# A change to a kernel

A Trainium2 kernel in raw Bass. Each change is traced through the code before it is run; then its result is given, and at the end why.

## The inputs

From the reference program:

~~~python
D_MODEL = 1024
BATCH = 1
SEQ = 128
DEPTH = 1
DEC_BATCH = 1
DEC_SEQ = 1024
PAST_LEN = 128
GRID_W = 64
D_MIX = D_MODEL
N_HEADS_A = 4
HEAD_DIM_A = 64
V_DIM_A = 2 * HEAD_DIM_A
D_ATTN = N_HEADS_A * V_DIM_A
D_RG = D_MIX - D_ATTN
RG_BLOCKS = 8
RG_BLOCK_W = D_RG // RG_BLOCKS
RG_C = 8.0
CONV_W = 4
CONV_PAD_LEFT = 2
D_FF = 2816
N_MOD = 9
D_IN = 3 * D_ATTN + 2 * D_RG
ROPE_BASE = 10000.0
QBLOCK = 128
EPS = 1e-6
kernel_name = 'hymba_diffattn_rglru_macaron_dit_step'
_drawn_inputs = setup_inputs
def setup_inputs(seed: int = 0) -> dict:
    key = jax.random.key(seed)
    ks = jax.random.split(key, 32)
    f32 = jnp.float32
    nrm = lambda kk, shape, s: jax.random.normal(kk, shape, f32) * s
    a0 = jax.random.uniform(ks[24], (DEPTH, 2, D_RG), f32, 0.9, 0.999)
    return {
        'x_prompt': nrm(ks[0], (BATCH, SEQ, D_MODEL), 1.0),
        'x_sample': nrm(ks[1], (DEC_BATCH, DEC_SEQ, D_MODEL), 1.0),
        'cache_attn_k': nrm(ks[2], (DEC_BATCH, DEPTH, PAST_LEN, N_HEADS_A, 2 * HEAD_DIM_A), 1.0),
        'cache_attn_v': nrm(ks[3], (DEC_BATCH, DEPTH, PAST_LEN, N_HEADS_A, V_DIM_A), 1.0),
        'state_rglru': nrm(ks[4], (DEC_BATCH, DEPTH, 2, D_RG), 0.5),
        'c': nrm(ks[5], (DEC_BATCH, D_MODEL), 1.0),
        'c_ctx': nrm(ks[6], (D_MODEL,), 1.0),
        'norm_g': 1.0 + nrm(ks[7], (DEPTH, 3, D_MODEL), 0.01),
        'w_mod': nrm(ks[8], (DEPTH, D_MODEL, N_MOD * D_MODEL), D_MODEL ** -0.5),
        'b_mod': nrm(ks[9], (DEPTH, N_MOD * D_MODEL), 0.01),
        'ffn_w_gate': nrm(ks[10], (DEPTH, 2, D_MODEL, D_FF), D_MODEL ** -0.5),
        'ffn_w_up': nrm(ks[11], (DEPTH, 2, D_MODEL, D_FF), D_MODEL ** -0.5),
        'ffn_w_down': nrm(ks[12], (DEPTH, 2, D_FF, D_MODEL), D_FF ** -0.5),
        'w_in': nrm(ks[13], (DEPTH, D_MODEL, D_IN), D_MODEL ** -0.5),
        'w_out': nrm(ks[14], (DEPTH, D_MIX, D_MODEL), D_MIX ** -0.5),
        'diff_lambda': nrm(ks[15], (DEPTH, 4, HEAD_DIM_A), 0.1),
        'subln_g': 1.0 + nrm(ks[16], (DEPTH, V_DIM_A), 0.01),
        'conv_w': nrm(ks[17], (DEPTH, CONV_W, D_RG), CONV_W ** -0.5),
        'conv_b': nrm(ks[18], (DEPTH, D_RG), 0.01),
        'rg_w_r': nrm(ks[19], (DEPTH, 2, RG_BLOCKS, RG_BLOCK_W, RG_BLOCK_W), RG_BLOCK_W ** -0.5),
        'rg_b_r': nrm(ks[20], (DEPTH, 2, D_RG), 0.01),
        'rg_w_i': nrm(ks[21], (DEPTH, 2, RG_BLOCKS, RG_BLOCK_W, RG_BLOCK_W), RG_BLOCK_W ** -0.5),
        'rg_b_i': nrm(ks[22], (DEPTH, 2, D_RG), 0.01),
        'rg_lambda': jnp.log(a0) - jnp.log1p(-a0),
        'final_g': 1.0 + nrm(ks[23], (D_MODEL,), 0.01),
    }
def setup_inputs(seed=0):
    import zlib
    import numpy as np
    out = dict(_drawn_inputs(seed))
    spreads = {}
    factors = {'cache_attn_k': 36.832,
     'cache_attn_v': 32.208,
     'state_rglru': 13.732,
     'norm_g': 5.923,
     'b_mod': 2.69,
     'subln_g': 200.0,
     'conv_b': 13.313,
     'rg_b_r': 48.387,
     'rg_b_i': 35.796,
     'final_g': 197.181}
    for name, (base, spread) in spreads.items():
        noise = np.random.default_rng([zlib.crc32(name.encode()), seed]).standard_normal(out[name].shape)
        drawn = base * np.exp(spread * noise) if base else spread * noise
        out[name] = __import__('jax').numpy.asarray(drawn.astype(out[name].dtype))
    for name, factor in factors.items():
        out[name] = (out[name] * factor).astype(out[name].dtype)
    return out
~~~

## The kernel

This version passes the check below. Parts that the changes do not touch are left out, as marked.

~~~python
import math
from contextlib import ExitStack
import numpy as np
import concourse.bass as bass
from concourse import mybir
F32 = mybir.dt.float32
F32R = mybir.dt.float32r
ACT = mybir.ActivationFunctionType
ALU = mybir.AluOpType
AX = mybir.AxisListType
P = 128
D = 1024
KT = D // P
CTX = 128
LAT = 1024
T = CTX + LAT
CH = 384
NC = T // CH
# ... lines 19 to 23 left out
NH = 4
DH = 64
# ... lines 26 to 29 left out
SLOTS = 4
# ... lines 31 to 44 left out
QT = T // P
TILES = NH * QT
KEY_TILES = [1] + [9] * 8
# ... lines 48 to 56 stand in the diff
SEG = 7
QK = 2 * NH
SQUARES = [[(c, k) for c in range(NC) for k in range(KT)] for z in range(4)]
SQUARES[2] = [(c, k) for ks in (range(4), (4, 5), (6, 7)) for c in range(NC) for k in ks]
def groups_before(u):
    return u // QT * GROUPS + GROUP0[u % QT]
def chunk(c):
    return slice(c * CH, (c + 1) * CH)
# ... lines 65 to 71 left out
def conds(c):
    if c == 0:
        return [(0, 0, CTX), (1, CTX, CH)]
    return [(1, c * CH, (c + 1) * CH)]
def build(nc, a, out):
    ctx = ExitStack()
    with ctx:
        def sem(name):
            return ctx.enter_context(nc.semaphore(name))
        def sb(name, shape, dt=F32, stack=ctx):
            return stack.enter_context(nc.sbuf_tensor("sb_" + name, shape, dt))
# ... lines 83 to 90 left out
        gbias = sb("gbias", [P, RGT, 2, 2])
        glam = sb("glam", [P, 2, RGT * 2])
        h0 = sb("h0", [P, RGT, 2])
# ... lines 94 to 101 stand in the diff
        rows = sb("rows", [P, 4])
        dshift = sb("dshift", [P, 4])
        acts = ExitStack()
        with ExitStack() as s:
            stage = [sb(f"stage{b}", [P, 4, 1024], F32, s) for b in range(PRE)]
# ... lines 107 to 112 stand in the diff
            with ExitStack() as q:
                last_raw = sb("last_raw", [P, 3 * HALF], F32, q)
            r2L = sb("r2L", [P, 3 * HALF], F32R, s)
            with ExitStack() as q:
# ... lines 117 to 119 left out
            modp = sb("modp", [P, 512], F32, s)
            cs = sb("cs", [P, KT, 32], F32, s)
            cin = sb("cin", [P, KT, 2], F32, s)
# ... lines 123 to 128 stand in the diff
            wjH = sb("wjH", [P, 2, 1024], F32R, s)
            wjL = sb("wjL", [P, 2, 1024], F32R, s)
        with ExitStack() as s:
            rgs = sb("rgs", [P, 4, T], F32, s)
        with ExitStack() as s:
            sb("v_first", [P, 3, 512], F32, s)
            cosT = sb("cosT", [P, LAT], F32, s)
            sinT = sb("sinT", [P, LAT], F32, s)
            swp = sb("swp", [P, LAT], F32, s)
        v = sb("v", [P, T // P, 512], F32, mid)
        xr = sb("xr", [P, RGT, T], F32, mid)
        with ExitStack() as s:
            xg = sb("xg", [P, RGT, T], F32, s)
        with ExitStack() as s:
            vc = sb("vc", [P, 512], F32, s)
            kc = sb("kc", [P, NH, P], F32, s)
            ident = sb("ident", [P, P], F32, s)
            dl = sb("dl", [P, 4, DH], F32, s)
            nmx = sb("nmx", [P, 2, 2], F32, s)
            sums = sb("sums", [P, 3, 2], F32, s)
            rec = sb("rec", [P, 6, 2], F32, s)
            coef = sb("coef", [P, 3], F32, s)
# ... lines 151 to 156 stand in the diff
            pr = sb("pr", [P, 3, 2, UNIT], F32, s)
            pT = sb("pT", [P, 2, 9, P], F32, s)
        spill = nc.dram_tensor("hidden", [2 * FT, P, T], F32, kind="Internal").ap()
        xd = nc.dram_tensor("x_spilled", [KT, P, T], F32, kind="Internal").ap()
        ps = ctx.enter_context(nc.psum_tensor("ps", [P, 8, 512], F32))
# ... lines 162 to 166 left out
        raw_used = [sem(f"raw_used{s}") for s in range(SLOTS)]
# ... lines 168 to 218 left out
        v_ready = sem("v_ready")
# ... lines 220 to 230 left out
        rg_out = sem("rg_out")
        acst = sem("acst")
        outs = sem("outs")
# ... lines 234 to 239 stand in the diff
        pd_ready = sem("pd_ready")
        t_ready = sem("t_ready")
        t_done = sem("t_done")
# ... lines 243 to 252 left out
        xback = sem("xback")
        w_ready = sem("w_ready")
        w_x = sem("w_x")
        y_done = sem("y_done")
# ... lines 257 to 266 stand in the diff
            return c * KT + MIX_ORDERS[c].index(k) + 1
        def turn_bank(c, hd):
            return (1, 2, 4, 5)[hd] if c == 0 else 6 + hd % 2
        def attended(hd, t):
            return o_first[:, t * P:(t + 1) * P] if hd == 0 else v[:, t, (hd - 1) * P:hd * P]
# ... lines 272 to 277 left out
        def hid_at(h, g, f):
            return h[:, (g % 2) * 4 * T + f * T:(g % 2) * 4 * T + (f + 1) * T]
        def last_at(lo, f, r=None):
            b = (2 * lo + f) * T
            return (r2L if r is None else r)[:, b:b + T]
# ... lines 283 to 343 left out
        N_ACST = 16 * 6
        SL_IN = (2, 3, 0, 1)
        used_in = [FT + EARLY - 1] * 2 + [2 * (NB_MOD - PRE) + 1] * 2
        used_wo = [used_in[0] + 7, used_in[1] + 7, used_in[2] + 3, used_in[3] + 3]
        ff_base = (-1, used_wo[0] + 4)
# ... lines 349 to 362 left out
        def _(sp):
            def load_raw(slot, n, src):
                sp.wait_ge(raw_used[slot], n + 1)
                sp.dma_start(raw[:, slot], src).then_inc(raw_full[slot], 16)
            def load_one(z, u, n, f):
# ... lines 368 to 372 left out
                elif z:
                    sp.wait_ge(raw_used[u], ff_base[1] + 1)
# ... lines 375 to 386 left out
            def mod_load(b, q, n):
                src = a["w_mod"][b, q]
                sp.wait_ge(raw_used[mod_slot(q)], n + 2)
# ... lines 390 to 432 left out
            def ffn_loads(z):
# ... lines 434 to 450 left out
                for f in range(MAIN, FT):
# ... lines 452 to 455 left out
                    elif f == FT - 2:
# ... lines 457 to 467 left out
                    elif f == FT - 2:
# ... lines 469 to 503 left out
            for e in range(4):
# ... lines 505 to 507 left out
                load_raw(SL_IN[e], used_in[SL_IN[e]], a["w_in"][e])
# ... lines 509 to 514 left out
            for n in range(2):
                load_raw(n, second_use(n), a["w_in"][8 + n])
            for n in range(2):
                load_raw(2 + n, used_in[2 + n] + 1, a["w_v"][n])
            for n in range(2, QK + 4):
                load_raw(n % 2, second_use(n), a["w_in"][8 + n if n < QK else 4 + n - QK])
            sp.wait_ge(rg_y, RGT)
            for dst, name in ((cosT, "cos"), (sinT, "sin")):
                sp.dma_start(dst[:], a[name]).then_inc(acst, 16)
            sp.dma_start(out["h"], hout[:]).then_inc(outs, 16)
            for n in range(2, 4):
                load_raw(n, used_in[n] + 2, a["w_v"][n])
            sp.wait_ge(rg_out, RGT)
            for dst, name in ((vc, "vc"), (ident, "ident")):
                sp.dma_start(dst[:], a[name]).then_inc(acst, 16)
            sp.dma_start(kc[:], a["kc"].rearrange("h p t -> p h t")).then_inc(acst, 16)
            sp.dma_start(dl[:].rearrange("p a b -> p (a b)"), a["dl"].partition_broadcast(P)).then_inc(acst, 16)
            sp.wait_ge(v_ev, 18)
# ... lines 533 to 544 stand in the diff
                for f in range(2):
                    load_raw(f, i + (used_wo[f] + 1), a["w_out"][i * 2 + (2 + f)])
            load_one(1, 0, 0, MAIN)
            load_one(1, 1, 0, MAIN)
# ... lines 549 to 551 left out
                    sp.wait_ge(y_done, c * KT + k + 1)
                    at = chunk(chunk_at(3, c))
                    sp.dma_start(out["y"][k, :, at], x[:, k, at]).then_inc(y_out, 16)
# ... lines 555 to 560 stand in the diff
                    for t in range(3 * c, 3 * c + 3):
                        o = attended(hd, t)
                        m = pool.tensor_scalar(o, o, ss[:, hd, t:t + 1], None, ALU.mult)
                    m.then_inc(o_nrm_pool, 1)
        @blk.tensor
        def _(pe):
            def three(o, wH, wL, xH, xL, begin, end):
                pe.matmul(o, wH, xH, start=begin, stop=False)
                pe.matmul(o, wH, xL, start=False, stop=False)
                return pe.matmul(o, wL, xH, start=False, stop=end)
            def stats(z, c):
# ... lines 572 to 574 left out
                for q in range(4):
                    m = pe.matmul(ps[32 * q:32 * q + 32, stats_bank(z, c), 0:CH // 4], ones[:, 0:32],
                                  sum_buf(z, c)[:, q * CH // 4:(q + 1) * CH // 4], start=True, stop=True,
                                  tile_position=(0, 32 * q))
# ... lines 579 to 583 left out
            def quadrants(bank, at, weights, src, begin, end):
                for r in range(4):
                    m = pe.matmul(by_tile(ps[32 * r:32 * r + 32, bank, at:at + P]), weights, by_quadrant(src)[:, r],
                                  start=begin, stop=end, tile_position=(0, 32 * r))
# ... lines 588 to 609 left out
            def first_chunk(z, u, n, w, between=None, index=0):
                bank = 3 + u + 2 * (index % 2)
                for k in range(KT):
# ... lines 613 to 619 left out
                    at, slot = slice(k % 4 * P, (k % 4 + 1) * P), early_slot(index, o)
                    m = three(ps[:, bank, 0:CH], wH[:, slot, at], wL[:, slot, at], hv(hH, 0, k), hv(hL, 0, k), k == 0, k == KT - 1)
                m.then_inc(p_w[u], 1)
            def product(bank, done, slot, b, begin, end, fresh=None):
                for k in range(4):
                    if fresh is not None:
                        pe.wait_ge(op_lo, fresh + 4 * OP_ORDER.index(b) + k + 1)
                    dst, at = ps[:, bank, 0:CH], slice(k * P, (k + 1) * P)
                    pe.matmul(dst, wH[:, slot, at], opv(0, b, k), start=begin and k == 0, stop=False, skip_group_check=True)
# ... lines 629 to 748 left out
            def in_chunk(e, c, o, slot_n):
                f = e % 2
                inH, inL = (wjH, wjL) if e in (2, 3) else (wiH, wiL)
                pe.wait_ge(raw_used[SL_IN[e]], slot_n + 2)
                pe.wait_ge(m_ev, o + 1)
                for k in range(KT):
# ... lines 755 to 763 left out
                    elif (e, c, k) == (1, 0, 4):
# ... lines 765 to 771 left out
            def later_chunk(i):
                n, c, o = i // NC, i % NC, 12 + i
                f = n % 2
                pe.wait_ge(raw_used[f], second_use(n) + 2)
# ... lines 776 to 779 left out
                for s in range(3 * KT):
# ... lines 781 to 784 left out
                    at = slice(k * P, (k + 1) * P)
# ... lines 786 to 794 left out
            def v_part(n, half, bank=None):
                hf, t = n // 9, n % 9
                tk = slice(t % 3 * P, (t % 3 + 1) * P)
                for k in range(4 * half, 4 * half + 4):
                    wv = slice((k % 4) * 256, (k % 4 + 1) * 256)
# ... lines 800 to 803 left out
            for g in range(5):
                for half in range(2):
                    if g % 3 == 0:
                        pe.wait_ge(raw_used[2 + half], used_in[2 + half] + g // 3 + 3)
                    for n in range(3 * g, 3 * g + 3):
                        if half == 0 and n < 6:
                            pe.wait_ge(m_ev, 6 + 43 + n)
                        elif half == 0:
                            pe.wait_ge(v_ev, n - 5)
                        m = v_part(n, half)
                        if half:
                            m.then_inc(v_ready, 1)
                    if half == 0 and g == 2:
                        m.then_inc(v_half, 1)
            def v_last(n):
# ... lines 819 to 822 left out
                m.then_inc(v_ready, 1)
            def outputs(c, hd):
                if hd < NH - 1:
                    pe.wait_ge(o_nrm_pool, c * (NH - 1) + hd + 1)
                else:
                    pe.wait_ge(o_nrm, c + 1)
                if c == 0 and hd == 0:
                    pe.wait_ge(e_done, 2 * TILES)
                elif c == 1 and hd == 0:
                    pe.wait_ge(o_done, TILES)
                elif c and hd > 1:
                    pe.wait_ge(mix_lo, mixed(c, hd - 2))
                elif c == 2:
                    pe.wait_ge(mix_lo, mixed(1, hd + 2))
# ... lines 837 to 854 stand in the diff
                if g == 0:
                    pe.wait_ge(pd_ready, u + 1)
                n = groups_before(u) + g
                if n:
                    pe.wait_ge(t_done, n)
                for k in range(3 * g, min(3 * g + 3, KEY_TILES[u % QT])):
                    m = pe.transpose(ps[:, 6, (k % 3) * P:(k % 3 + 1) * P], probs(u, 0)[:, k * P:(k + 1) * P], ident[:])
                m.then_inc(t_ready, 1)
            def values(u, part):
                hd, q = u // QT, u % QT
                nk = KEY_TILES[q]
# ... lines 866 to 869 left out
                for k in range(5 * part, min(5 + 4 * part, nk)):
                    at = slice(hd * P, (hd + 1) * P)
# ... lines 872 to 876 left out
            pe.wait_ge(acst, N_ACST)
            pe.wait_ge(roped, 1)
            pe.wait_ge(v_ev, 15)
            for u in range(TILES + 3):
# ... lines 881 to 885 left out
                elif u == 2:
# ... lines 887 to 892 left out
                if u == TILES:
                    for hd in range(NH - 1):
                        outputs(0, hd)
            def out_chunk(i, c, between=None):
                for f in range(2):
                    pe.wait_ge(raw_used[f], i + (used_wo[f] + 2))
# ... lines 899 to 908 left out
            def first_mix(f, ks, begin, end):
                for k in ks:
                    pe.wait_ge(mix_lo, mixed(0, k))
                    m = three(ps[:, f * NC, 0:CH], wiH[:, f, k * P:(k + 1) * P], wiL[:, f, k * P:(k + 1) * P],
                              hv(hH, 0, k), hv(hL, 0, k), begin and k == ks[0], end)
                if end:
                    m.then_inc(w_ready, 1)
            for f in range(2):
                pe.wait_ge(raw_used[f], used_wo[f] + 2)
                first_mix(f, MIX_ORDERS[0][:KT - 1], True, False)
            outputs(0, NH - 1)
# ... lines 920 to 929 left out
            def last_chunks(at_stats, at_spread, c, before=None):
                def between(n):
                    if n == at_stats:
                        stats(2, c)
                    elif n == at_spread:
# ... lines 935 to 945 left out
        def _(act):
            act.sem_inc(m_ev, 6)
            act.sem_inc(o_ss, 1)
            def cast(dst, slot, n, free=None):
# ... lines 950 to 952 left out
                act.activation(dst, raw[:, slot], ACT.Copy).then_inc(w_hi, 1)
# ... lines 954 to 964 left out
            def root_of(z, c):
# ... lines 966 to 968 left out
                act.activation(quart, ps[:, stats_bank(z, c), 0:CH // 4], ACT.Sqrt, bias=eps[:, 0:1]).then_inc(rt["sd"], 1)
            def root_copy(z, c):
# ... lines 971 to 973 left out
                act.activation(rstd if z % 2 or c < 2 else rstd2, ps[:, stats_bank(z, c), 0:CH],
                               ACT.Copy).then_inc(rt["rs"], 1)
            def h_hi(z, c, tiles=range(KT)):
                s, at = nrm[z], chunk_at(z, c)
                for k in tiles:
                    act.wait_ge(s["hf"], c * KT + k + 1)
                    for cond, b, e in conds(at):
                        b, e = b - at * CH, e - at * CH
                        m = act.activation(hv(hH, at, k)[:, b:e], tmp[:, 2 + k % 2, b:e], ACT.Identity,
                                           bias=mod[:, 3 * z * KT + k, cond:cond + 1])
# ... lines 984 to 986 left out
            def one_cast(o, full, used=None, slot=None, other=False):
# ... lines 988 to 990 left out
                act.activation(wH[:, o if slot is None else slot], raw_of(o, other), ACT.Copy).then_inc(one_hi[o], 1)
# ... lines 992 to 994 left out
            def sum_cast(o, n, slot=None):
                at = o if slot is None else slot
                act.wait_ge(sum_done, n)
                act.activation(wH[:, at], wide[:, 8 + at], ACT.Copy).then_inc(sum_hi, 1)
# ... lines 999 to 1014 left out
            def feature_act(z, i, j, fresh=False):
# ... lines 1016 to 1026 left out
                act.activation(tmp[:, 1], ps[:, 0, 0:CH], ACT.Copy).then_inc(x_copy, 1)
# ... lines 1028 to 1053 left out
            def tail_act(z, n):
# ... lines 1055 to 1068 left out
                act.activation(tmp[:, 1], ps[:, 0, 0:CH], ACT.Copy).then_inc(x_copy, 1)
# ... lines 1070 to 1080 left out
            def last_act(z):
# ... lines 1082 to 1085 left out
                act.activation(tmp[:, 1], ps[:, 0, 0:CH], ACT.Copy).then_inc(x_copy, 1)
# ... lines 1087 to 1102 left out
            def dn_cast(z, n):
# ... lines 1104 to 1110 left out
                act.activation(wH[:, down_slot(t), 0:w], raw[:, s // 2, s % 2 * 512:s % 2 * 512 + w], ACT.Copy).then_inc(dn_hi, 1)
            def hid_cast(z, g, f):
                act.wait_ge(*hid_loaded(z, g, f))
                if g == RARE:
                    act.activation(last_at(0, f), last_at(1, f, last_raw), ACT.Copy).then_inc(hid_hi, 1)
                else:
                    act.activation(hid_at(hH, g, f), hid_at(hid_raw, g, f), ACT.Copy).then_inc(hid_hi, 1)
# ... lines 1118 to 1181 left out
            act.activation(lnorm[:, 8:16], lnorm[:, 0:8], ACT.Exp).then_inc(rl_exp, 1)
# ... lines 1183 to 1202 left out
            def in_evac(dst, o):
                act.wait_ge(m_ready, o + 1)
                act.activation(dst, ps[:, o % 6, 0:CH], ACT.Copy).then_inc(m_ev, 1)
# ... lines 1206 to 1217 left out
            def v_evac(n):
                act.wait_ge(v_ready, n + 1)
                if n == 3:
                    act.wait_ge(roped, 1)
                act.activation(v[:, n % 9, n // 9 * 256:(n // 9 + 1) * 256], ps[:, n % 6 if n < 15 else 6 + (n - 15) % 2, 0:256],
                               ACT.Copy).then_inc(v_ev, 1)
            act.wait_ge(spilled, 16 * KT)
            act.wait_ge(nrm[1]["h"], NC * KT)
            def later_evac(i):
                n, c, o = i // NC, i % NC, 12 + i
                if n < QK:
                    act.wait_ge(m_ready, o + 1)
                    alone(act)
                    act.activation(x[:, n, chunk(c)], ps[:, o % 6, 0:CH], ACT.Copy,
                                   scale=DH ** -0.5 if n < NH else 1.0).then_inc(m_ev, 1)
# ... lines 1233 to 1236 left out
                elif c == NC - 1:
                    cast(wiH[:, n % 2], 2 + n % 2, used_in[2 + n % 2] + 1)
            for j in range(RGT):
# ... lines 1240 to 1242 left out
                for n in range(12):
                    c, g = n % NC, n // NC
                    act.wait_ge(gate_ready, j * 12 + n + 1)
                    act.activation(rgs[:, g, chunk(c)], ps[:, 6 + n % 2, 0:CH], ACT.Sigmoid,
                                   bias=gbias[:, j, g // 2, g % 2:g % 2 + 1]).then_inc(gate_ev, 1)
                act.wait_ge(gate_ev, j * 12 + 12)
                for d in range(2):
                    act.activation(rg_decay(d), rg_r(d), ACT.Exp, scale=glam[:, 0, 2 * j + d:2 * j + d + 1]).then_inc(rg_a, 1)
# ... lines 1251 to 1265 left out
            for i in range(SEG * (RGT - 1) + 6, (QK + 4) * NC):
                if i == (QK + 2) * NC:
                    act.wait_ge(rg_y, RGT)
# ... lines 1269 to 1275 stand in the diff
                v_evac(n)
                if n == 8:
                    cast(wiH[:, 1], 3, used_in[3] + 2)
                elif n == 13:
                    act.wait_ge(acst, N_ACST)
                    act.wait_ge(lam_p, 1)
                    act.activation(lams[:, 2:4], lams[:, 0:2], ACT.Exp).then_inc(lam_e, 1)
            def p_copy(u, g):
                w = min(3, KEY_TILES[u % QT] - 3 * g)
                if 0 <= u < TILES and w > 0:
                    act.wait_ge(t_ready, groups_before(u) + g + 1)
                    act.activation(pT[:, u % 2, 3 * g:3 * g + w].rearrange("p k n -> p (k n)"), ps[:, 6, 0:w * P],
                                   ACT.Copy).then_inc(t_done, 1)
# ... lines 1289 to 1296 stand in the diff
                act.wait_ge(o_ss, u + 1)
                act.activation(tmp[:, 3, 0:P], attended(hd, t), ACT.Square,
                               accum_out=ss[:, hd, t:t + 1]).then_inc(o_ss, 1)
            def roots_of_outputs(h0_, h1):
                act.wait_ge(o_ss, 1 + h1 * 9)
                act.activation(ss[:, h0_:h1], ss[:, h0_:h1], ACT.Sqrt, bias=eps[:, 0:1], scale=1.0 / P).then_inc(o_sd, 1)
            def mix_high(c, k):
                if (c, k) == (0, 0):
                    act.wait_ge(t_ready, groups_before(TILES - 1))
                elif (c, k) == (1, 4):
                    act.wait_ge(o_done, TILES)
                if k < NH:
                    act.wait_ge(ot_ready, c * NH + k + 1)
                    act.activation(hv(hH, c, k), ps[:, turn_bank(c, k), 0:CH], ACT.Copy,
                                   scale=subg[:, 0:1]).then_inc(mix_hi, 1)
                else:
                    act.activation(hv(hH, c, k), xr[:, k - 4, chunk(c)], ACT.Copy).then_inc(mix_hi, 1)
            for u in range(TILES + 4):
                p_copy(u - 2, 0)
                exps(u, 0)
                exps(u, 1)
# ... lines 1318 to 1323 stand in the diff
                if u == TILES:
                    for k in MIX_ORDERS[0][:KT - 1]:
                        mix_high(0, k)
                if u == (NH - 1) * QT + 4:
                    roots_of_outputs(0, NH - 1)
                if (NH - 1) * QT + 5 <= u < (NH - 1) * QT + 7:
                    f = u - (NH - 1) * QT - 5
                    cast(wiH[:, f], f, used_wo[f])
            roots_of_outputs(NH - 1, NH)
            mix_high(0, NH - 1)
# ... lines 1334 to 1336 left out
            with act.Fori(0, 2) as i:
                for f in range(2):
                    cast(wiH[:, f], f, i + (used_wo[f] + 1), (w_ready, i * 6 + (5 + f)))
# ... lines 1340 to 1344 left out
            for f in range(2):
                cast(wiH[:, f], f, 2 + (used_wo[f] + 1), (w_ready, 12 + (5 + f)))
# ... lines 1347 to 1358 left out
            for k in range(KT):
# ... lines 1360 to 1362 left out
                elif k == 3:
                    root_of(2, 1)
                elif k == 5:
# ... lines 1366 to 1372 left out
        def _(dve):
# ... lines 1374 to 1378 left out
            def lo(dst, slot, n, hi, count):
                dve.wait_ge(w_hi, count)
                dve.tensor_tensor(dst, raw[:, slot], hi.bitcast(F32), ALU.subtract).then_inc(raw_used[slot], 1)
            def flat(w):
                return w.rearrange("p k n -> p (k n)")
            for s in range(SLOTS):
                dve.sem_inc(raw_used[s], 1)
# ... lines 1386 to 1464 left out
            def final(c, between=None):
                dve.wait_ge(rt["rs"], 3 * 3 + c + 1)
                for k in range(KT):
                    xt = x[:, k, chunk(chunk_at(3, c))]
                    dve.scalar_tensor_tensor(xt, xt, fg[:, k:k + 1], rstd, ALU.mult, ALU.mult).then_inc(y_done, 1)
# ... lines 1470 to 1473 left out
            def one_low(o, n, slot=None, other=False):
                at = o if slot is None else slot
                dve.wait_ge(one_hi[o], n)
                dve.tensor_tensor(wL[:, at], raw_of(o, other), wH[:, at].bitcast(F32), ALU.subtract).then_inc(one_lo[o], 1)
            def early_low(z, u, n):
                for o in ((A11, A12), (A21, A22))[u]:
                    one_low(o, ones_of(z, o) + n + 1, early_slot(n, o), apart(z, n))
                if apart(z, n):
                    dve.wait_ge(one_lo[(A12, A22)[u]], 2)
                    dve.sem_inc(raw_used[2 + u], 1)
# ... lines 1484 to 1491 left out
            def sum_low(o, n, slot=None):
                at = o if slot is None else slot
                dve.wait_ge(sum_hi, n)
                dve.tensor_tensor(wL[:, at], wide[:, 8 + at], wH[:, at].bitcast(F32), ALU.subtract).then_inc(sum_lo, 1)
# ... lines 1496 to 1499 left out
            def op_front(z, p):
# ... lines 1501 to 1506 left out
                dve.tensor_tensor(op_raw(T1, p), op_raw(T3, p), op_raw(B11, p), ALU.subtract).then_inc(front, 1)
                dve.tensor_tensor(op_raw(T3, p), op_raw(B22, p), op_raw(T3, p), ALU.subtract).then_inc(front, 1)
                dve.wait_ge(front, base + 5)
                dve.tensor_tensor(op_raw(T2, p), op_raw(B22, p), op_raw(T1, p), ALU.subtract).then_inc(front, 1)
                dve.wait_ge(front, base + 7)
                dve.tensor_tensor(op_raw(T4, p), op_raw(B21, p), op_raw(T2, p), ALU.subtract).then_inc(front, 1)
# ... lines 1513 to 1525 left out
            def mod_part(b, q, n, slot_n):
# ... lines 1527 to 1540 left out
                dve.sem_inc(raw_used[slot], 1)
# ... lines 1542 to 1669 left out
            def dn_low(z, n):
# ... lines 1671 to 1674 left out
                dve.tensor_tensor(wL[:, at, 0:w], raw[:, s // 2, s % 2 * 512:s % 2 * 512 + w], wH[:, at, 0:w].bitcast(F32),
                                  ALU.subtract).then_inc(dn_lo[s], 1)
            def hid_low(z, g, f):
                dve.wait_ge(hid_hi, FT * z + hid_count(g) + f + 1)
                if g == RARE:
                    dve.tensor_tensor(last_at(1, f), last_at(1, f, last_raw), last_at(0, f).bitcast(F32),
                                      ALU.subtract).then_inc(hid_lo, 1)
                else:
                    dve.tensor_tensor(hid_at(hL, g, f), hid_at(hid_raw, g, f), hid_at(hH, g, f).bitcast(F32),
                                      ALU.subtract).then_inc(hid_lo, 1)
            def ffn_dve(z):
# ... lines 1686 to 1741 left out
                for u in range(2):
                    dve.sem_inc(raw_used[u], FT + EARLY - (z == 0))
# ... lines 1744 to 1827 left out
            def conv(j):
# ... lines 1829 to 1831 left out
                for tap, off in ((0, -2), (1, -1), (3, 1)):
                    for b, end in ((0, CTX), (CTX, T)):
# ... lines 1834 to 1845 left out
            def lows(j, place):
# ... lines 1847 to 1849 left out
            for j in range(RGT):
                lows(j, "start")
# ... lines 1852 to 1856 left out
                lows(j, "inputs")
# ... lines 1858 to 1862 left out
                lows(j, "squares")
                for d in range(2):
                    dve.wait_ge(rg_s, 2 * j + d + 1)
                    link(dve.tensor_tensor(rg_i(d), rg_r(d), rg_i(d), ALU.mult))
                    for b, end, init in ((0, CTX, 0.0), (CTX, T, h0[:, j, d:d + 1])):
                        s = slice(b, end) if d == 0 else slice(end - 1, b - 1 if b else None, -1)
                        link(dve.tensor_tensor_scan(rg_r(d)[:, s], rg_decay(d)[:, s], rg_i(d)[:, s], init,
                                                    ALU.mult, ALU.add))
                    last_t = CTX - 1 if d == 0 else 0
                    link(dve.tensor_copy(hout[:, j, d:d + 1], rg_r(d)[:, last_t:last_t + 1]))
                    if d == 0:
                        lows(j, "scan")
                dve.tensor_tensor(xr[:, j], rg_r(0), rg_r(1), ALU.add).then_inc(rg_y, 1)
                lows(j, "end")
            swap = [(p + 16) % 32 for p in range(32)]
            def rope(e):
                xt = x[:, e, CTX:T]
                link(dve.stream_shuffle(swp[:], xt, swap))
                link(dve.tensor_tensor(xt, xt, cosT[:], ALU.mult))
                link(dve.tensor_tensor(swp[:], swp[:], sinT[:], ALU.mult))
                link(dve.tensor_tensor(xt, xt, swp[:], ALU.add))
# ... lines 1884 to 1888 left out
            dve.wait_ge(acst, N_ROPE)
            for e in range(KT):
# ... lines 1891 to 1893 left out
                elif e == 2:
                    v_low(0, 0)
                elif e == 4:
                    v_low(0, 1)
            dve.sem_inc(roped, 1)
            rg_gated(0)
            for kk in range(2):
# ... lines 1901 to 1906 stand in the diff
                link(dve.tensor_reduce(lams[:, j:j + 1], dl[:, 2 * j], AX.X, ALU.add))
            dve.sem_inc(lam_p, 1)
            dve.wait_ge(lam_e, 1)
            link(dve.tensor_tensor(nlam[:], lams[:, 3:4], lams[:, 2:3], ALU.subtract))
# ... lines 1911 to 1917 stand in the diff
                link(dve.reciprocal(rec[:, u % 6], sums[:, r]))
                link(dve.scalar_tensor_tensor(coef[:, r:r + 1], sums[:, r, 0:1], nlam[:, 0:1],
                                              rec[:, u % 6, 1:2], ALU.mult, ALU.mult))
                dve.scalar_tensor_tensor(probs(u, 0), probs(u, 1), coef[:, r:r + 1], probs(u, 0), ALU.mult,
                                         ALU.add).then_inc(pd_ready, 1)
            def output(u):
                dve.wait_ge(o_ready, u + 1)
                if u == QT:
                    dve.wait_ge(outs, 48)
                dve.tensor_scalar(attended(u // QT, u % QT), ps[:, 7, 0:P], rec[:, u % 6, 0:1], None,
                                  ALU.mult).then_inc(o_done, 1)
            def p_copy(u):
                if 0 <= u < TILES and KEY_TILES[u % QT] > 3:
                    dve.wait_ge(t_ready, groups_before(u) + 2)
                    dve.tensor_copy(flat(pT[:, u % 2, 3:6]), ps[:, 6, 0:3 * P]).then_inc(t_done, 1)
            def mix_low(c, k):
                dve.wait_ge(mix_hi, mixed(c, k))
                hi = hv(hH, c, k).bitcast(F32)
                if k < NH:
                    m = dve.scalar_tensor_tensor(hv(hL, c, k), ps[:, turn_bank(c, k), 0:CH], subg[:, 0:1], hi,
                                                 ALU.mult, ALU.subtract)
                else:
                    m = dve.tensor_tensor(hv(hL, c, k), xr[:, k - 4, chunk(c)], hi, ALU.subtract)
                m.then_inc(mix_lo, 1)
            for u in range(TILES + 3):
                if u < TILES:
                    for m in range(2):
                        maxima(u, m)
                p_copy(u - 2)
                if 1 <= u <= TILES:
# ... lines 1948 to 1953 stand in the diff
                if u == TILES + 1:
                    for k in MIX_ORDERS[0][:KT - 1]:
                        mix_low(0, k)
                if u == (NH - 1) * QT + 5:
                    dve.wait_ge(o_sd, 1)
                    dve.reciprocal(ss[:, 0:NH - 1], ss[:, 0:NH - 1]).then_inc(o_rec, 1)
            dve.wait_ge(o_sd, 2)
            link(dve.reciprocal(ss[:, NH - 1], ss[:, NH - 1]))
            def sub_norm(c):
                for t in range(3 * c, 3 * c + 3):
                    o = attended(NH - 1, t)
                    m = dve.tensor_scalar(o, o, ss[:, NH - 1, t:t + 1], None, ALU.mult)
                m.then_inc(o_nrm, 1)
            sub_norm(0)
            mix_low(0, NH - 1)
# ... lines 1969 to 1974 left out
            def w_add(i, c, f):
                dve.wait_ge(w_ready, i * 6 + (2 * c + f + 1))
                for cond, b, e in conds(c):
                    xt = x[:, i * 2 + f, b:e]
                    m = dve.scalar_tensor_tensor(xt, ps[:, f * NC + c, b - c * CH:e - c * CH],
                                                 mod[:, i * 2 + (5 * KT + f), cond:cond + 1], xt, ALU.mult, ALU.add)
# ... lines 1981 to 2011 left out
            def rest(k):
                if k == 2:
                    w_add(3, 2, 0)
                elif k == 3:
                    inverse_of(2, 1)
                elif k == 5:
                    w_add(3, 2, 1)
                elif k == 7:
# ... lines 2020 to 2025 left out
def program(nc, shapes):
    a = {name: nc.dram_tensor("in_" + name, list(shape), F32, kind="ExternalInput").ap() for name, shape in shapes.items()}
    out = {name: nc.dram_tensor("out_" + name, list(shape), F32, kind="ExternalOutput").ap()
           for name, shape in (("y", (KT, P, T)), ("k", (NH, P, P)), ("v", (P, 512)), ("h", (P, RGT, 2)))}
    return build(nc, a, out)
def rope_tables():
    n = DH // 4
    inv = (np.float32(10000.0) ** (-np.arange(n, dtype=np.float32) / np.float32(n))).astype(np.float32)
    tok = np.arange(LAT)
# ... lines 2035 to 2095 left out
~~~

## The check

Each version is built for the chip and then run in the instruction-level simulator with its race detector on. The run must end, and the outputs must be finite and agree with the reference within bounds. A version can fail by a data race, a semaphore race, a deadlock, NaN or inf, wrong values, a read of memory that it has not written, or a refusal by the build. The simulator fills memory that was never written with NaN and refuses most reads of bytes that still belong to an earlier tile. The race detector takes semaphore waits and drains, with what follows from them, as order. Queue order serves between TensorE's matmuls and transposes, except in the row-tile case below; on another engine it does not order a compute instruction's write after an earlier compute instruction's read, whatever the distance. It also counts as data races, when nothing orders them, two engines on one PSUM bank and 32-partition quadrant, reads included; two matmuls from different row tiles of one tiling mode into one bank and quadrant; and two Pool instructions in which different Q7 cores both read or both write the same 16 partitions, the cores being counted from each operand's start partition. A wait on an engine's compute instruction covers its earlier compute instructions. Most reads of SBUF or PSUM bytes last written under another tensor's name are refused, padding included.

## Change 1, to the kernel above

~~~diff
--- before.py
+++ after.py
@@ -48,9 +48,9 @@
 GROUP0 = [0] + [1 + 3 * t for t in range(9)]
 GROUPS = GROUP0[9]
 UNIT = LAT + 128
-PIECES = ((0, 0, 512), (0, 512, 1024), (1, 0, 512), (0, 1024, UNIT), (1, 512, 1024), (1, 1024, UNIT))
 MIX_ORDERS = ((0, 1, 2, 4, 5, 6, 7, 3), (4, 5, 6, 7, 0, 1, 2, 3), (4, 5, 6, 7, 0, 1, 2, 3))
 MIX_ORDER = MIX_ORDERS[1]
+SPLIT_AT = {1: (1, 0), 3: (1, 1), 5: (2, 0), 7: (2, 1), 11: (3, 0), 13: (3, 1)}
 LAM_INIT = 0.8 - 0.6 * math.exp(0.0)
 KEYS = T + 128
 GRID_W = 64
@@ -94,8 +94,14 @@
         subg = sb("subg", [P, 1])
         hout = sb("hout", [P, RGT, 2])
         lnorm = sb("lnorm", [P, 32])
+        with ExitStack() as s:
+            q_first = sb("q_first", [P, 2, LAT], F32R, s)
         raw = sb("raw", [P, SLOTS, 1024])
+        with ExitStack() as s:
+            qk_rest = sb("qk_rest", [P, KT, T], F32R, s)
         x = sb("x", [P, KT, T])
+        with ExitStack() as s:
+            qk_split = sb("qk_split", [P, LAT], F32R, s)
         tmp = sb("tmp", [P, 5, CH])
         rq = sb("rq", [P, 512])
         rstd, quart = rq[:, 0:CH], rq[:, CH:CH + CH // 4]
@@ -107,6 +113,9 @@
         hH = sb("hH", [P, NC * KT * CH], F32R, acts)
         with ExitStack() as s:
             hid_raw = sb("hid_raw", [P, NC * KT * CH], F32, s)
+        with ExitStack() as s:
+            qstack = sb("qstack", [P, NH - 1, 2, LAT], F32R, s)
+            kstack1 = sb("kstack1", [P, 2, UNIT], F32R, s)
         hL = sb("hL", [P, NC * KT * CH], F32R, acts)
         with ExitStack() as s:
             r2H = sb("r2H", [P, 3 * HALF], F32R, s)
@@ -123,6 +132,8 @@
             bmod = sb("bmod", [P, 9 * KT, 2], F32, s)
         rstd2 = modp[:, 0:CH]
         mid = ExitStack()
+        with ExitStack() as s:
+            kstack2 = sb("kstack2", [P, 2, UNIT], F32R, s)
         wiH = sb("wiH", [P, 2, 1024], F32R, mid)
         wiL = sb("wiL", [P, 2, 1024], F32R, mid)
         with ExitStack() as s:
@@ -151,6 +162,9 @@
             ss = sb("ss", [P, NH, 9], F32, s)
             lams = sb("lams", [P, 4], F32, s)
             nlam = sb("nlam", [P, 1], F32, s)
+            kstack0 = sb("kstack0", [P, 2, UNIT], F32R, s)
+            kcH = sb("kcH", [P, NH, P], F32R, s)
+            kcL = sb("kcL", [P, NH, P], F32R, s)
         mid.close()
         acts.close()
         with ExitStack() as s:
@@ -234,6 +248,10 @@
         lam_p = sem("lam_p")
         lam_e = sem("lam_e")
         roped = sem("roped")
+        qk_hi = sem("qk_hi")
+        qk_lo = sem("qk_lo")
+        qk_moved = sem("qk_moved")
+        qk_in = sem("qk_in")
         s_ready = sem("s_ready")
         mx_ready = sem("mx_ready")
         e_done = sem("e_done")
@@ -257,10 +275,17 @@
         passed = sem("passed")
         y_out = sem("y_out")
         ssf = ss[:].rearrange("p h t -> p (h t)")
-        psf = ps[:].rearrange("p b n -> p (b n)")
         o_first = raw[:, 2:4].rearrange("p a n -> p (a n)")
         def unit(u, m):
-            return psf[:, m * 1536:m * 1536 + KEY_TILES[u % QT] * P]
+            return ps[:, 3 * m:3 * m + 3, 0:CH] if u % QT else ps[:, 3 * m, 0:P]
+        def by_bank(row):
+            return row.rearrange("p (a n) -> p a n", a=3)
+        def queries(hd):
+            return qstack[:, hd - 1] if hd else q_first[:]
+        def keys_of(hd):
+            return (kstack0, kstack1, kstack2, kstack0)[hd]
+        def tile_hi(hd, is_k):
+            return 2 * hd + is_k + 1 + (hd > 0)
         def probs(u, m):
             return pr[:, u % 3, m, 0:KEY_TILES[u % QT] * P]
         def mixed(c, k):
@@ -533,12 +558,13 @@
             sp.dma_start(out["v"], v[:, 0]).then_inc(outs, 16)
             sp.wait_ge(m_ev, 6 + 12 + QK * NC)
             sp.dma_start(out["k"].rearrange("h p t -> p h t"), x[:, 4:8, 0:CTX]).then_inc(outs, 16)
-            load_raw(0, used_wo[0], a["w_out"][0])
-            load_raw(1, used_wo[1], a["w_out"][1])
             sp.wait_ge(outs, 48)
             sp.wait_ge(spilled, 16 * KT)
             for hd in range(NH):
                 sp.wait_ge(s_ready, (hd + 1) * 2 * QT)
+                if hd == 0:
+                    load_raw(0, used_wo[0], a["w_out"][0])
+                    load_raw(1, used_wo[1], a["w_out"][1])
                 for k in (hd, hd + NH):
                     sp.dma_start(x[:, k], xd[k]).then_inc(xback, 16)
             with sp.Fori(0, 3) as i:
@@ -555,6 +581,36 @@
             sp.wait_ge(y_out, 16 * NC * KT)
         @blk.gpsimd
         def _(pool):
+            top, bottom = slice(0, DH), slice(DH, P)
+            def stack_queries(hd):
+                pool.wait_ge(qk_hi, tile_hi(hd, 0))
+                if hd == 0:
+                    for s in range(2):
+                        pool.wait_ge(raw_used[s], used_wo[s] + 1)
+                elif hd == 1:
+                    pool.wait_ge(v_ready, 18)
+                for m, r in ((0, top), (1, bottom)):
+                    for to in (top, bottom):
+                        pool.dma_start(queries(hd)[to, m], qk_split[r]).then_inc(qk_moved, 16)
+            def stack_keys(hd):
+                pool.wait_ge(qk_hi, tile_hi(hd, 1))
+                if hd:
+                    pool.wait_ge(qk_in, 96 * hd)
+                if hd == 3:
+                    pool.wait_ge(s_ready, 2 * QT)
+                for m, r in ((0, top), (1, bottom)):
+                    pool.dma_start(keys_of(hd)[r, m, 0:LAT], qk_split[r]).then_inc(qk_moved, 16)
+                pool.wait_ge(qk_lo, tile_hi(hd, 1))
+                lows = qk_rest[:, hd + NH, CTX:T]
+                for m, r, to in ((0, top, bottom), (1, bottom, top)):
+                    pool.dma_start(keys_of(hd)[to, m, 0:LAT], lows[r]).then_inc(qk_in, 16)
+                pool.wait_ge(qk_lo, 3)
+                for m, r, to in ((0, top, bottom), (1, bottom, top)):
+                    pool.dma_start(keys_of(hd)[r, m, LAT:UNIT], kcH[r, hd]).then_inc(qk_in, 16)
+                    pool.dma_start(keys_of(hd)[to, m, LAT:UNIT], kcL[r, hd]).then_inc(qk_in, 16)
+            for hd in range(NH):
+                stack_queries(hd)
+                stack_keys(hd)
             pool.wait_ge(o_rec, 1)
             for c in range(NC):
                 for hd in range(NH - 1):
@@ -837,18 +893,43 @@
                 for k in range(3):
                     m = pe.transpose(ps[:, turn_bank(c, hd), k * P:(k + 1) * P], attended(hd, c * 3 + k), ident[:])
                 m.then_inc(ot_ready, 1)
+            def context_scores(u):
+                hd = u // QT
+                for m in range(2):
+                    if u:
+                        pe.wait_ge(e_done, 2 * u + m - 1)
+                    r = slice(m * DH, (m + 1) * DH)
+                    pe.matmul(unit(u, m), x[r, hd, 0:P], x[r, hd + NH, 0:P], start=True, stop=True,
+                              tile_position=(m * DH, 0)).then_inc(s_ready, 1)
+            def stacked_scores(u, m, begin):
+                hd, q = u // QT, u % QT
+                for p in range(3):
+                    mm = pe.matmul(ps[:, 3 * m + p, 0:CH], queries(hd)[:, m, (q - 1) * P:q * P],
+                                   keys_of(hd)[:, m, p * CH:(p + 1) * CH], start=begin, stop=not begin)
+                return mm
+            def low_scores(u, m, p, begin):
+                hd, q = u // QT, u % QT
+                r = slice(m * DH, (m + 1) * DH)
+                return pe.matmul(ps[:, 3 * m + p, 0:CH], qk_rest[r, hd, q * P:(q + 1) * P],
+                                 keys_of(hd)[r, m, p * CH:(p + 1) * CH], start=begin, stop=not begin,
+                                 tile_position=(m * DH, 0))
             def scores(u):
                 hd, q = u // QT, u % QT
-                for m, b, e in ((0, 0, P), (1, 0, P)) if q == 0 else PIECES:
-                    if b == 0 and 2 * u + m > 1:
-                        pe.wait_ge(e_done, 2 * u + m - 1)
-                    r = slice(m * DH, (m + 1) * DH)
-                    at = CTX if q else 0
-                    keys = kc[r, hd] if b == LAT else x[r, hd + NH, at + b:at + e]
-                    mm = pe.matmul(unit(u, m)[:, b:e], x[r, hd, q * P:(q + 1) * P], keys, start=True, stop=True,
-                                   tile_position=(m * DH, 0))
-                    if e == (UNIT if q else P):
-                        mm.then_inc(s_ready, 1)
+                if q == 0:
+                    context_scores(u)
+                    return
+                if q == 1:
+                    pe.wait_ge(qk_lo, tile_hi(hd, 0))
+                    pe.wait_ge(qk_moved, 96 * hd + 96)
+                    pe.wait_ge(qk_in, 96 * hd + 96)
+                pe.wait_ge(e_done, 2 * u - 1)
+                stacked_scores(u, 0, True)
+                pe.wait_ge(e_done, 2 * u)
+                for p in range(3):
+                    mm = low_scores(u, 0, p, False)
+                    low_scores(u, 1, p, True)
+                mm.then_inc(s_ready, 1)
+                stacked_scores(u, 1, False).then_inc(s_ready, 1)
             def group(u, g):
                 if 3 * g >= KEY_TILES[u % QT]:
                     return
@@ -1269,7 +1350,17 @@
                 later_evac(i)
                 if i % NC == NC - 1:
                     gelu_of(i // NC - QK)
+            def qk_high(hd, is_k):
+                if hd or is_k:
+                    act.wait_ge(qk_moved, 96 * hd + 64 * is_k)
+                act.activation(qk_split[:], x[:, hd + NH * is_k, CTX:T], ACT.Copy).then_inc(qk_hi, 1)
             for n in range(15):
+                if n == 4:
+                    qk_high(0, 0)
+                elif n == 10:
+                    qk_high(0, 1)
+                    act.wait_ge(acst, N_ACST)
+                    act.activation(kcH[:], kc[:], ACT.Copy).then_inc(qk_hi, 1)
                 if n == 6:
                     act.wait_ge(v_half, 1)
                     cast(wiH[:, 0], 2, used_in[2] + 2)
@@ -1289,8 +1380,8 @@
             def exps(u, m):
                 if u < TILES:
                     act.wait_ge(mx_ready, 2 * u + m + 1)
-                    act.activation(probs(u, m), unit(u, m), ACT.Exp, bias=nmx[:, u % 2, m:m + 1],
-                                   accum_out=sums[:, u % 3, m:m + 1]).then_inc(e_done, 1)
+                    act.activation(by_bank(probs(u, m)) if u % QT else probs(u, m), unit(u, m), ACT.Exp,
+                                   bias=nmx[:, u % 2, m:m + 1], accum_out=sums[:, u % 3, m:m + 1]).then_inc(e_done, 1)
             def out_squares(u):
                 hd, t = u // QT, u % QT
                 act.wait_ge(o_done, u + 1)
@@ -1318,6 +1409,8 @@
                 if u == 1:
                     for n in range(15, 18):
                         v_evac(n)
+                if u in SPLIT_AT:
+                    qk_high(*SPLIT_AT[u])
                 p_copy(u - 2, 2)
                 if u >= 4:
                     out_squares(u - 4)
@@ -1901,6 +1994,15 @@
                 v_low(1, kk)
             for j in range(1, RGT):
                 rg_gated(j)
+            def qk_low(hd, is_k):
+                xt = x[:, hd + NH * is_k, CTX:T]
+                dve.wait_ge(qk_hi, tile_hi(hd, is_k))
+                dve.tensor_tensor(qk_rest[:, hd + NH * is_k, CTX:T], xt, qk_split[:].bitcast(F32),
+                                  ALU.subtract).then_inc(qk_lo, 1)
+            qk_low(0, 0)
+            qk_low(0, 1)
+            dve.wait_ge(qk_hi, 3)
+            dve.tensor_tensor(kcL[:], kc[:], kcH[:].bitcast(F32), ALU.subtract).then_inc(qk_lo, 1)
             dve.wait_ge(acst, N_ACST)
             for j in range(2):
                 link(dve.tensor_tensor(dl[:, 2 * j], dl[:, 2 * j], dl[:, 2 * j + 1], ALU.mult))
@@ -1911,7 +2013,8 @@
             link(dve.tensor_scalar(nlam[:], nlam[:], -LAM_INIT, None, ALU.add))
             def maxima(u, m):
                 dve.wait_ge(s_ready, 2 * u + m + 1)
-                dve.tensor_reduce(nmx[:, u % 2, m:m + 1], unit(u, m), AX.X, ALU.max, negate=True).then_inc(mx_ready, 1)
+                dve.tensor_reduce(nmx[:, u % 2, m:m + 1], unit(u, m), AX.XY if u % QT else AX.X, ALU.max,
+                                  negate=True).then_inc(mx_ready, 1)
             def difference(u):
                 r = u % 3
                 dve.wait_ge(e_done, 2 * u + 2)
@@ -1948,6 +2051,8 @@
                     difference(u - 1)
                 if u >= 3:
                     output(u - 3)
+                if u - 1 in SPLIT_AT:
+                    qk_low(*SPLIT_AT[u - 1])
                 if u in (TILES - 1, TILES):
                     f = u - TILES + 1
                     lo(wiL[:, f], f, None, wiH[:, f], whi_wo + f + 1)
~~~

### Trace

1. The hunks in order.
   - Constants: `PIECES` goes, `SPLIT_AT` comes, keyed by attention step u.
   - Overlays: `q_first` under `raw`, `qk_rest` under `x`, `qk_split` under `tmp`.
   - Overlays: `qstack` and `kstack1` under `hL`, `kstack2` under `wiH`/`wiL`.
   - The stack with `vc`, `kc` and `ident`: `kstack0`, `kcH`, `kcL` added.
   - Semaphores `qk_hi`, `qk_lo`, `qk_moved`, `qk_in`.
   - `unit` becomes three banks of 384 columns, banks 0-2 and 3-5; helpers `queries`, `keys_of`, `tile_hi`.
   - SP: loads of `w_out` 0 and 1 move behind the head 0 scores.
   - Pool: new DMAs build the stacks.
   - PE: scores become stacked F32R products plus low products.
   - ACT: `qk_high`, the `kcH` copy, `exps` over three banks.
   - DVE: `qk_low`, `kcL`, `maxima` over XY.

2. Overlay sizes. `q_first` is 2*1024*4 = 8192 B, which is raw slots 0 and 1. `qk_split` is 4096 B of `tmp`, whose rows are 1536 B, so it covers rows 0, 1 and part of 2. `out_squares` writes `tmp[:, 3]`, from byte 4608, which is clear of it. `qstack` 24576 + `kstack1` 9216 = 33792 B, within `hL`'s 36864 B. `kstack2` is 9216 B: all of `wiH` (8192 B) and 1024 B of `wiL`. These fit.

3. Counts. ACT raises `qk_hi` for (0,0), (0,1), `kcH`, then (1,0), (1,1), up to (3,1): values 1 to 9. `tile_hi(0,0)` = 1, `tile_hi(0,1)` = 2, `tile_hi(1,0)` = 4, `tile_hi(3,1)` = 9. DVE raises `qk_lo` in the same order. `qk_moved` gains 4*16 + 2*16 = 96 per head; `qk_in` gains 2*16 + 4*16 = 96 per head. PE waits `96 * hd + 96` on both at q = 1. The counts agree.

4. Does the new score arithmetic form legal groups? The query stack holds the high part of half m in both partition halves; the key stack holds the high keys in one and the low keys in the other, so one 128-row matmul gives hi·hi + hi·lo. `low_scores` adds low query times high key from `keys_of(hd)[r, m]`, where r is exactly the half that received `qk_split[r]`. For m = 0 the group starts in `stacked_scores(u, 0, True)` and stops in `low_scores`; for m = 1 it starts in `low_scores` and stops in the stacked product. Row tiles 0 and 64 write banks p and 3 + p, which differ. Each output is 384 fp32, inside one bank. The operands are legal.

5. Are the scores' PSUM reuses ordered? For u = 2, banks 0-2 wait `e_done >= 3`, which is `exps(1, 0)`; banks 3-5 wait `e_done >= 4`, which is `exps(1, 1)`. `exps` follows `maxima` through `mx_ready`. Banks 6 and 7 are untouched. That closes.

6. Is `qk_split` safe when overwritten for heads 1 to 3? Its readers are Pool's DMAs and DVE's `qk_low`. ACT waits `qk_moved`, which covers the DMAs. For DVE, at u = 3 ACT has passed `exps(3, ...)`, so it waited on `mx_ready` for u = 3. DVE issues `maxima(3, ...)` after its u = 2 trip, where `u - 1 in SPLIT_AT` runs `qk_low(1, 0)`. The wait therefore covers that read. The same holds at u = 5, 7, 11, 13. For (1,0) at u = 1, the scores needed `qk_in >= 96`, which Pool issues after `qk_lo >= 3`.

7. The remaining case is (0,1), before the attention loop. Which wait orders ACT's second write of `qk_split` after DVE's `qk_low(0, 0)` read?
   - ACT at n = 4 runs `qk_high(0, 0)`, `qk_hi` = 1.
   - ACT at n = 10 runs `qk_high(0, 1)` behind `act.wait_ge(qk_moved, 64)`, with no wait on `qk_lo`.
   - Pool issues those four DMAs after `qk_hi >= 1` and `raw_used[s] >= used_wo[s] + 1`, s = 0, 1. With `used_wo[0] = used_in[0] + 7`, that counts one `w_in` use and six second uses of the slot, the last of them in the `lows` phase, before the rope, for slot 0 and after `rope(0)` for slot 1, both ahead of `qk_low(0, 0)`.
   - So `qk_moved >= 64` says nothing about `qk_low(0, 0)`.

8. Could ACT's other waits supply the order? By n = 10 ACT has passed `v_evac(9)`, so `v_ready >= 10`. PE gives that in g = 3, half 1, after `raw_used[3] >= used_in[3] + 4`, met by `v_low(1, 1)`. DVE's order is `v_low(1, kk)`, then `rg_gated(1)` onward, then `qk_low(0, 0)`. The wait covers only instructions up to `v_low(1, 1)`; the read comes later. The casts at n = 6 and n = 8 load V weights, whose slot releases also come no later than `v_low(1, 1)`. `acst >= N_ACST` is waited on after `qk_high(0, 1)`, not before, and the `acst` loads hang on `rg_out`, not `qk_lo`.
   No printed wait joins the two. The Trainium skill's architecture page states that engines run in parallel and synchronize only through semaphores, so ACT may overwrite `qk_split` with key highs while DVE still reads query highs. That is a write after read with nothing ordering it.

9. Is `kstack0` safe at its first write? It lies in the stack that follows `v` and `xr`, at the place where `xg` ([P, RGT, T], 4608 B per j) lay. Ahead of it stand `vc` 2048, `kc` 2048, `ident` 512, `dl` 1024 and small tiles, so it begins about 6 KB in and covers `xg` j = 1 and beyond. The loads into `vc` and `ident` wait `rg_out >= RGT`. Pool's first writes of `kstack0` wait only `qk_hi >= 2`, which ACT raises before its `acst` wait. If `rg_gated(1..3)` reads `xg`, as the allocation and the `rg_out` guard suggest, those reads are unordered too. The body of `rg_gated` is left out, so this remains a second suspicion.

10. Other reuses. `stack_queries(1)` waits `v_ready >= 18`, so the PE reads of `hL` and `wiH`/`wiL` for V are over before `qstack`, `kstack1` and `kstack2` are written. `cast(wiH[:, f], ...)` at u = 32 follows `exps(32)`, past head 2's scores. `kstack0`'s second filling waits `s_ready >= 18`, past head 0. `load_raw(0, ...)` waits the same 18 before covering `q_first`. `mix_low` writes `hL` at u = 37, after all `maxima`. Context scores read `x` columns 0:128, which `qk_rest` never writes.

11. Can it hang? Pool's queue needs `qk_hi` 1, 2 and `qk_lo` 2, 3; DVE's `kcL` needs `qk_hi` 3; ACT needs `acst`, loaded after `rg_out`. None of these waits on the scores, so these close no cycle with the scores. The `w_out` loads now wait for `s_ready` 18, long before ACT casts at u = 32.

12. Weighing. The certain fault is the `qk_split` overwrite by `qk_high(0, 1)` against `qk_low(0, 0)`: the missing order is in the printed lines whatever the timing, and the race detector counts it. The possible `kstack0` over `xg` overlap is of the same kind. If DVE were late the values would be wrong as well, but the race is expected first. The forecast is a data race on SBUF.

Verdict before the run: it fails with a data race (chance of passing: 5 in 100).

### Result

The version failed with a data race.

~~~text
RaceCondition: Single-core race (core 0)
WRITE(sb_qk_split) without proper synchronization with prior op READ(sb_qk_split) which is DVE instruction #1380, but this WRITE is only synchronized with DVE instructions through #1376.
Prior Instruction I-17092 : DVE TensorTensor wait:S[qk_hi]>=1 out=[dt.float32r@sb_qk_rest_set+128:[[9216, 128], [1, 1024]]] in=[dt.float32@sb_x_set+128:[[9216, 128], [1, 1024]], dt.float32@sb_qk_split_set:[[1024, 128], [1, 1024]]] op=AluOpType.subtract  update:S[qk_lo]++1
Current Instruction I-13224 : ACT Activation wait:S[qk_moved]>=64 out=[dt.float32r@sb_qk_split_set:[[1024, 128], [1, 1024]]] in=[dt.float32@sb_x_set+4736:[[9216, 128], [1, 1024]], 0, 1, 0] func=ActivationFunctionType.Copy  update:S[qk_hi]++1
~~~

## Trying a fix

Step 7 found it: DVE #1380 is `qk_low(0, 0)` and the ACT write, whose x offset +4736 is tile 4, is `qk_high(0, 1)`. Its waits reach only DVE #1376. The repair must order that read first; the first `qk_lo` increment does, just before the write.

~~~diff
--- before.py
+++ after.py
@@ -1359,4 +1359,5 @@
                     qk_high(0, 0)
                 elif n == 10:
+                    act.wait_ge(qk_lo, 1)
                     qk_high(0, 1)
                     act.wait_ge(acst, N_ACST)
~~~

The wait puts `qk_low(0, 0)` before the overwrite. It also puts the DVE instructions of `rg_gated` before `qk_hi` reaches 2, which likely closes the `kstack0` suspicion. DVE needs only `qk_hi >= 1` and casts that ACT issues at n = 6 and 8, so no cycle is seen. Later overwrites are covered through `mx_ready`. No space changes. The remaining risk is a fault in the attention loop that this early race hid. Chance of passing: 77 in 100.

The patched version passed the check.

The run confirms the patch in the simulator; the patched version was not run on a chip. The wait cures the fault: the first `qk_lo` increment comes from the read itself. It gives up the overlap of ACT's second copy with `qk_low(0, 0)` and the DVE work queued before it; the evacuations behind that copy already stood behind the wait for `acst`. A second staging buffer for the keys would keep that overlap, if 4096 B can be found and the first writes of `kstack0` are ordered after any reads of `xg` in another way. What the forecast says of `rg_gated` is a guess at left-out lines, and no run tested it alone.

## Why change 1 failed

The check's rule decides: a write on one engine after another engine's read needs an order that follows from semaphore waits or drains. A count of finished DMAs speaks for the DMAs and what was ordered before them, not for a DVE reader outside that order. Before the change there was no `qk_split` to refill, since the scores read `x` and `kc` directly.

A chip would be exposed too: the Trainium skill's architecture page calls unsynced concurrent access to one memory a real hazard. A late DVE would subtract key highs from queries (not run).

The trace in hindsight. Steps 7 and 8 decided it.

Step 8 slips in "the `acst` loads hang on `rg_out`": four of the six do (`vc`, `ident`, `kc`, `dl`), while `cos` and `sin` hang on `rg_y`. The argument does not need it. Step 7's "in the `lows` phase" rests on left-out bodies.

Step 9's doubt about `kstack0` over `xg` rests on the left-out `rg_gated`; the failing run did not show it. The patched version orders any such DVE reads: Pool's `qk_hi >= 2` now follows `qk_lo >= 1`, and `qk_low(0, 0)` is queued after every `rg_gated`, which a wait on it covers. The passing run supports steps 4, 5, 10 and 11, in the simulator only.

To carry over. When a change gives one staging buffer several readers on different engines, check that each refill waits on every reader's own semaphore, or is ordered after it by another path, especially the first refill, before the main loop supplies incidental order.
